# A change to a kernel

A Trainium2 kernel in Tile for eight cores. Each change is traced through the code before it is run; then its result is given, and at the end why.

## The inputs

From the reference program:

~~~python
D_MODEL = 1024
BATCH = 1
SEQ = 2048
DEPTH = 2
HEAD_DIM = 64
Q_HEADS = 8
KV_HEADS = 2
GROUP = Q_HEADS // KV_HEADS
ATTN_WIDTH = Q_HEADS * HEAD_DIM
KV_WIDTH = KV_HEADS * HEAD_DIM
WINDOW = 128
BLOCK = 128
POOL_WIDTH = D_MODEL - ATTN_WIDTH
POOL_WINDOWS = (2, 4, 8, 16)
POOL_GROUPS = len(POOL_WINDOWS)
POOL_GC = POOL_WIDTH // POOL_GROUPS
EVEN_IN = ATTN_WIDTH + 2 * KV_WIDTH + ATTN_WIDTH + POOL_WIDTH + POOL_WIDTH
EVEN_MIX = ATTN_WIDTH + POOL_WIDTH
CONV_WIDTH = D_MODEL
CONV_K = 31
ODD_IN = 3 * CONV_WIDTH
EPS = 1e-6
NEG = -1e30
N_EVEN = (DEPTH + 1) // 2
N_ODD = DEPTH // 2
kernel_name = "hybrid_swa_pool_conformer_sandwich"
_drawn_inputs = setup_float32
def setup_float32(seed: int = 0) -> dict:
    key = jax.random.key(0)
    ks = jax.random.split(key, 16)
    f32 = jnp.float32
    nrm = lambda k, shape, s: jax.random.normal(k, shape, f32) * s
    return {
        'x': nrm(ks[0], (BATCH, SEQ, D_MODEL), 1.0),
        'pre_norm': 1.0 + nrm(ks[1], (DEPTH, D_MODEL), 0.05),
        'post_norm': 1.0 + nrm(ks[2], (DEPTH, D_MODEL), 0.05),
        'a_w_in': nrm(ks[3], (N_EVEN, D_MODEL, EVEN_IN), D_MODEL ** -0.5),
        'a_sinks': nrm(ks[4], (N_EVEN, Q_HEADS), 0.5),
        'b_pool_w': nrm(ks[5], (N_EVEN, POOL_GROUPS, POOL_GC, POOL_GC), POOL_GC ** -0.5),
        'b_pool_scale': 1.0 + nrm(ks[6], (N_EVEN, POOL_WIDTH), 0.1),
        'ab_w_out': nrm(ks[7], (N_EVEN, EVEN_MIX, D_MODEL), EVEN_MIX ** -0.5),
        'c_w_in': nrm(ks[8], (N_ODD, D_MODEL, ODD_IN), D_MODEL ** -0.5),
        'c_dw_w': nrm(ks[9], (N_ODD, CONV_K, 1, CONV_WIDTH), CONV_K ** -0.5),
        'c_dw_b': nrm(ks[10], (N_ODD, CONV_WIDTH), 0.02),
        'c_ln_g': 1.0 + nrm(ks[11], (N_ODD, CONV_WIDTH), 0.05),
        'c_ln_b': nrm(ks[12], (N_ODD, CONV_WIDTH), 0.02),
        'c_w_out': nrm(ks[13], (N_ODD, CONV_WIDTH, D_MODEL), CONV_WIDTH ** -0.5),
    }
def setup_float32(seed=0):
    import zlib
    import numpy as np
    out = dict(_drawn_inputs(seed))
    spreads = {}
    factors = {'a_sinks': 4.598, 'c_ln_b': 4.863}
    for name, (base, spread) in spreads.items():
        noise = np.random.default_rng([zlib.crc32(name.encode()), seed]).standard_normal(out[name].shape)
        drawn = base * np.exp(spread * noise) if base else spread * noise
        out[name] = __import__('jax').numpy.asarray(drawn.astype(out[name].dtype))
    for name, factor in factors.items():
        out[name] = (out[name] * factor).astype(out[name].dtype)
    return out
def setup_inputs():
    return {k: jnp.asarray(v).astype(jnp.bfloat16) for k, v in setup_float32(0).items()}
~~~

## The kernel

This version passes the check below.

~~~python
import numpy as np
import ml_dtypes
import concourse.bass as bass
import concourse.tile as tile
from concourse import mybir
from concourse.libnrt import PhysicalAddress, logical_to_physical_core_id
from concourse.replica_groups import get_dma_mask_from_physical
BF = mybir.dt.bfloat16
F32 = mybir.dt.float32
AF = mybir.ActivationFunctionType
ALU = mybir.AluOpType
AX = mybir.AxisListType
D = 1024
EPS = 1e-6
NEG = -1e30
GROUPS = [list(range(8))]
def input_shard_spec():
    return {}
def _tables():
    bf = ml_dtypes.bfloat16
    ident = np.eye(128, dtype=np.float32)
    q = np.arange(128)[:, None]
    j = np.arange(128)[None, :]
    prev = (j > q)
    dist = np.where(prev, 128 + q - j, q - j).astype(np.float32)
    slopes = 2.0 ** (-8.0 * np.arange(1, 9) / 8)
    bias = np.stack([-s * dist for s in slopes], axis=1).reshape(128, 1024)
    lt = (q <= j).astype(np.float32)
    m32 = np.tile(np.eye(32, dtype=np.float32), (4, 1))
    ca = np.concatenate([ident, m32], axis=1)
    cb = np.concatenate([bias, np.tile(lt, (1, 4)), prev.astype(np.float32) * NEG], axis=1)
    pm = np.tile(prev, (1, 4)).astype(np.int16)
    percore = np.zeros((8, 128, 66), np.float32)
    for c in range(8):
        percore[c, :, 0] = 1.0 if c > 0 else 0.0
        percore[c, :, 1] = 0.0 if c > 0 else 1.0
        for g, w in enumerate((2, 4, 8, 16)):
            for t in range(16):
                cnt = min(w, t + 1) if c == 0 else w
                percore[c, :, 2 + g * 16 + t] = w / cnt
    return ca.astype(bf), cb.astype(bf), pm, percore
def kernel(tc, ins, outs):
    nc = tc.nc
    V, S, G, T = nc.vector, nc.scalar, nc.gpsimd, nc.tensor
    out = outs[0]
    ca_np, cb_np, pm_np, pc_np = _tables()
    ca_d = nc.inline_tensor(ca_np, "k_ca")
    cb_d = nc.inline_tensor(cb_np, "k_cb")
    pm_d = nc.inline_tensor(pm_np, "k_pm")
    pc_d = nc.inline_tensor(pc_np, "k_pc")
    NCB = cb_np.shape[1]
    x = ins["x"]
    pid = nc.partition_id()
    pidv = V.partition_id()
    from contextlib import ExitStack
    with ExitStack() as es:
        wp = es.enter_context(tc.sbuf_pool(name="wp", bufs=1))
        ps = es.enter_context(tc.psum_pool(name="ps", bufs=8))
        wk = es.enter_context(tc.sbuf_pool(name="wk", bufs=2))
        dp = es.enter_context(tc.tile_pool(name="dp", bufs=1, space=bass.MemoryType.DRAM))
        s0 = ExitStack()
        l0 = s0.enter_context(tc.sbuf_pool(name="l0", bufs=1))
        def bank(shape, dt=F32):
            return ps.tile(shape, dt, name="bank", tag="bank")
        wA = l0.tile([128, 8, 2304], BF, name="wA")
        wO = l0.tile([128, 8, D], BF, name="wO")
        xs = wp.tile([128, 3, D], BF, name="xs")
        ca = wp.tile([128, ca_np.shape[1]], BF, name="ca")
        nc.scalar.dma_start(out=ca[:], in_=ca_d[:, :])
        ident, m32 = ca[:, 0:128], ca[:, 128:160]
        rowsA = l0.tile([16, 128], BF, name="rowsA")
        nc.scalar.dma_start(out=rowsA[:], in_=ins["pre_norm"].rearrange("l (n p) -> (l n) p", p=128))
        for t in (2, 1):
            nc.sync.dma_start(out=xs[:, t, :], in_=x[0, bass.ds(pid * 256 + (t - 1) * 128, 128), :])
        nc.sync.dma_start(out=xs[:, 0, :], in_=x[0, bass.ds(((pid + 7) % 8) * 256 + 128, 128), :])
        aw = ins["a_w_in"][0].rearrange("(k p) n -> p k n", p=128)
        pc = wp.tile([128, 66], F32, name="pc")
        nc.sync.dma_start(out=pc[:], in_=pc_d[bass.ds(pid, 1), :, :].rearrange("o p f -> p (o f)"))
        nc.sync.dma_start(out=wA[:, :, 512:768], in_=aw[:, :, 512:768])
        dww = wp.tile([31, D], BF, name="dww")
        nc.sync.dma_start(out=dww[:], in_=ins["c_dw_w"][0, :, 0, :])
        nc.sync.dma_start(out=wA[:, :, 0:512], in_=aw[:, :, 0:512])
        cb = l0.tile([128, NCB], BF, name="cb")
        nc.sync.dma_start(out=cb[:], in_=cb_d[:, :])
        bias = cb[:, 0:1024].rearrange("p (h j) -> p h j", h=8)
        ltm = cb[:, 1024:1536]
        negp = cb[:, 1536:1664]
        pmk = l0.tile([128, 512], mybir.dt.int16, name="pmk")
        nc.sync.dma_start(out=pmk[:], in_=pm_d[:, :])
        sink = wp.tile([128, 8], BF, name="sink")
        nc.sync.dma_start(out=sink[:], in_=ins["a_sinks"][0:1, :].partition_broadcast(128))
        rowsB = l0.tile([28, 128], BF, name="rowsB")
        r0 = 0
        for src, n in ((ins["b_pool_scale"][0, :], 4), (ins["c_dw_b"][0, :], 8),
                       (ins["c_ln_g"][0, :], 8), (ins["c_ln_b"][0, :], 8)):
            nc.sync.dma_start(out=rowsB[r0:r0 + n, :], in_=src.rearrange("(n p) -> n p", p=128))
            r0 += n
        for lo, hi in ((1280, 1792), (1792, 2304), (768, 1280)):
            nc.sync.dma_start(out=wA[:, :, lo:hi], in_=aw[:, :, lo:hi])
        pw = l0.tile([128, 4, 128], BF, name="pw")
        nc.sync.dma_start(out=pw[:], in_=ins["b_pool_w"][0].rearrange("g c d -> c g d"))
        ow = ins["ab_w_out"][0]
        nc.sync.dma_start(out=wO[:, 4:8, :], in_=ow[512:1024, :].rearrange("(k p) n -> p k n", p=128))
        nc.sync.dma_start(out=wO[0:64, 0:4, :], in_=ow[0:256, :].rearrange("(k p) n -> p k n", p=64))
        nc.sync.dma_start(out=wO[64:128, 0:4, :], in_=ow[256:512, :].rearrange("(k p) n -> p k n", p=64))
        pgs = wp.tile([128, 2, D], BF, name="pgs")
        for l in range(2):
            nc.sync.dma_start(out=pgs[:, l, :], in_=ins["post_norm"][l:l + 1, :].partition_broadcast(128))
        wab = wp.tile([128, 8, 2048], BF, name="wab")
        wg = wp.tile([128, 8, 1024], BF, name="wg")
        cw = ins["c_w_in"][0].rearrange("(k p) n -> p k n", p=128)
        for lo in (1024, 0, 1536, 512):
            nc.sync.dma_start(out=wab[:, :, lo:lo + 512], in_=cw[:, :, lo:lo + 512])
        nc.sync.dma_start(out=wg[:], in_=cw[:, :, 2048:3072])
        junk = wp.tile([128, D], BF, name="junk")
        ones = wp.tile([128, 1], BF, name="ones")
        V.memset(ones[:], 1.0 / D)
        onesf = wp.tile([128, 128], F32, name="onesf")
        V.memset(onesf[:], 1.0)
        dum = wp.tile([128, 1], F32, name="dum")
        onesb = wp.tile([128, 128], BF, name="onesb")
        V.memset(onesb[:], 1.0)
        wT = l0.tile([128, 8, 32], BF, name="wT")
        V.memset(wT[:], 0.0)
        nhalf = wp.tile([128, 4], F32, name="nhalf")
        G.memset(nhalf[:], -0.5)
        def rstd_of(r, ss, more=0.0):
            G.tensor_scalar(r, ss, more, EPS, ALU.add, ALU.add)
            G.tensor_tensor(r, r, nhalf[:, 0:1], ALU.pow)
        ms = es.enter_context(tc.manual_schedule(engines={mybir.EngineType.PE, mybir.EngineType.Activation,
                                                          mybir.EngineType.DVE, mybir.EngineType.Pool}))
        S.activation(dum[:], onesf[:, 0:1], AF.Exp)
        warm = bank([128, 128])
        def warm_up(n):
            for _ in range(n):
                T.matmul(warm[:], onesb[:], onesb[:], start=True, stop=True)
        warm_up(36)
        vpa = bank([128, 16], BF)
        T.transpose(vpa[:], rowsA[:], ident[0:16, 0:16])
        pre = wp.tile([128, 16], F32, name="pre")
        g0, g1 = pre[:, 0:8], pre[:, 8:16]
        def to_features(xn, gvec, dst, c0):
            tp = bank([128, 8, 128], BF)
            for k in range(8):
                T.transpose(tp[:, k, :], xn[:, k * 128:(k + 1) * 128], ident)
            for k, m in ((0, 2), (2, 5)):
                V.tensor_tensor(dst[:, k:m, c0:c0 + 128], tp[:, k:m], gvec[:, k:m].unsqueeze(2).broadcast_to([128, m - k, 128]), ALU.mult)
            for k in range(5, 8):
                S.activation(dst[:, k, c0:c0 + 128], tp[:, k], AF.Copy, scale=gvec[:, k:k + 1])
        hT = l0.tile([128, 8, 384], BF, name="hT")
        ss0 = wp.tile([128, 4], F32, name="ss0")
        rs0 = wp.tile([128, 3], F32, name="rs0")
        S.activation(junk[:, 0:512], xs[:, 2, 0:512], AF.Square, scale=1.0 / 32, accum_out=ss0[:, 2:3])
        pooled = l0.tile([128, 4, 256], BF, name="pooled")
        V.tensor_tensor_reduce(pooled[:, 2:4].rearrange("p g s -> p (g s)"), xs[:, 2, 512:1024], xs[:, 2, 512:1024], 1.0 / D, 0.0, ALU.mult, ALU.add, ss0[:, 3:4])
        S.activation(junk[:], xs[:, 1, :], AF.Square, scale=1.0 / 32, accum_out=ss0[:, 1:2])
        S.activation(junk[:], xs[:, 0, :], AF.Square, scale=1.0 / 32, accum_out=ss0[:, 0:1])
        for t in (2, 1, 0):
            rstd_of(rs0[:, t:t + 1], ss0[:, t:t + 1], ss0[:, 3:4] if t == 2 else 0.0)
            if t == 0:
                G.tensor_tensor(rs0[:, 0:1], rs0[:, 0:1], pc[:, 0:1], ALU.mult)
        def normed(t):
            xn = wk.tile([128, D], BF, name="xn", tag="xn%d" % t, bufs=1)
            V.tensor_scalar(xn[:], xs[:, t, :], rs0[:, t:t + 1], None, ALU.mult)
            return xn
        xnB = normed(2)
        V.tensor_copy(pre[:], vpa[:])
        xnA = normed(1)
        warm_up(8)
        to_features(xnB, g0, hT, 256)
        warm_up(8)
        to_features(xnA, g0, hT, 128)
        KORD = (0, 1, 5, 2, 3, 4, 6, 7)
        def proj(ps_ap, w, rhs, c0, n):
            for k in KORD:
                T.matmul(ps_ap, w(k), rhs[:, k, c0:c0 + n], start=(k == 0), stop=(k == 7))
        def wcols(w, lo):
            return lambda k: w[:, k, lo:lo + 128]
        def proj_heads(ps_ap, lo, g, c0=128, n=256):
            for k in range(8):
                for b in range(2):
                    c = lo + 256 * b + 64 * g
                    T.matmul(ps_ap[64 * b:64 * b + 64], wA[:, k, c:c + 64], hT[:, k, c0:c0 + n],
                             start=(k == 0), stop=(k == 7))
        vs = l0.tile([128, 3, 128], BF, name="vs")
        vp = bank([128, 3, 128])
        def vproj(t):
            for k in range(8):
                T.matmul(vp[:, t], hT[:, k, t * 128:(t + 1) * 128], wA[:, k, 640:768], start=(k == 0), stop=(k == 7))
        vproj(2)
        vproj(1)
        to_features(normed(0), g0, hT, 0)
        cW = wp.tile([128, 32, 8, 32], BF, name="cW")
        wv = l0.tile([128, 8, 4, 8], BF, name="wv")
        def build_cw(ct):
            G.tensor_tensor(cW[:, ct * 4:ct * 4 + 4].rearrange("p g i c -> p (g i) c"),
                            m32.unsqueeze(1).broadcast_to([128, 32, 32]),
                            wv[:, ct].rearrange("p g i -> p (g i)").unsqueeze(2).broadcast_to([128, 32, 32]), ALU.mult)
        wtp = bank([128, 8, 32], BF)
        for ct in range(8):
            T.transpose(wtp[:, ct, 0:31], dww[:, ct * 128:(ct + 1) * 128], ident[0:31, 0:31])
        V.tensor_scalar(wT[:, :, 0:31], wtp[:, :, 0:31], 0.5, None, ALU.mult)
        nsink = wp.tile([128, 8], F32, name="nsink")
        V.tensor_scalar(nsink[:], sink[:], -1.0, None, ALU.mult)
        bias0 = l0.tile([128, 8, 128], BF, name="bias0")
        V.scalar_tensor_tensor(bias0[:], negp.unsqueeze(1).broadcast_to([128, 8, 128]), pc[:, 1:2],
                               bias, ALU.mult, ALU.add)
        qT = l0.tile([128, 4, 256], BF, name="qT")
        kT = l0.tile([128, 384], BF, name="kT")
        for gp in range(2):
            qp = bank([128, 2, 256])
            for e in range(2):
                proj_heads(qp[:, e], 0, 2 * gp + e)
            if gp == 0:
                S.mul(qT[:, 0:2], qp[:], 0.125)
                wvp = bank([128, 4, 8, 8])
                for gq in range(4):
                    for j in range(4):
                        T.matmul(wvp[32 * j:32 * j + 32, gq], ident[:, 32 * gq:32 * gq + 32], wT[:, :, 8 * j:8 * j + 8],
                                 start=True, stop=True)
                V.tensor_copy(wv[:], wvp[:].rearrange("p g c i -> p c g i"))
                for ct in range(3):
                    build_cw(ct)
            else:
                V.tensor_scalar(qT[:, 2:4], qp[:], 0.125, None, ALU.mult)
        kp = bank([128, 384])
        proj(kp[:], wcols(wA, 512), hT, 0, 384)
        S.copy(kT[:], kp[:])
        vproj(0)
        V.tensor_copy(vs[:], vp[:])
        vd = l0.tile([128, 2, 128], BF, name="vd")
        G.tensor_tensor(vd[:], vs[:, 1:3], vs[:, 0:2], ALU.subtract)
        vpb = bank([128, 28], BF)
        T.transpose(vpb[:], rowsB[:], ident[0:28, 0:28])
        vec = wp.tile([128, 28], F32, name="vec")
        V.tensor_copy(vec[:], vpb[:])
        psc, dwb, lng, lnb = vec[:, 0:4], vec[:, 4:12], vec[:, 12:20], vec[:, 20:28]
        def score_mm(qb, kvs=(0, 1)):
            bk = {kv: [bank([128, 4, 128]), bank([128, 4, 128])] for kv in kvs}
            for g in range(4):
                for n in range(2):
                    for kv in kvs:
                        r = slice(64 * kv, 64 * kv + 64)
                        c0 = 128 + qb * 128 - 128 * n
                        T.matmul(bk[kv][n][:, g], qT[r, g, qb * 128:qb * 128 + 128], kT[r, c0:c0 + 128], start=True, stop=True)
            return bk
        Ps = [l0.tile([128, 8, 128], BF, name="P%d" % i) for i in range(2)]
        def sm_max(qb, kv, bk):
            cur, prv = bk[kv]
            mrg = wk.tile([128, 4, 128], F32, name="mrg", tag="ptmp0")
            V.copy_predicated(cur[:], pmk[:].rearrange("p (g j) -> p g j", g=4), prv[:])
            nm = wk.tile([128, 4], F32, name="nm", tag="nm")
            for g in range(4):
                h = 4 * kv + g
                V.tensor_tensor_reduce(mrg[:, g], cur[:, g], bias0[:, h] if qb == 0 else bias[:, h], -1.0,
                                       nsink[:, h:h + 1], ALU.add, ALU.min, nm[:, g:g + 1])
            es_ = wk.tile([128, 4], F32, name="es", tag="es")
            V.tensor_tensor(es_[:], nm[:], nsink[:, 4 * kv:4 * kv + 4], ALU.subtract)
            return mrg, nm, es_
        def sm_exp(qb, kv, st_):
            mrg, nm, es_ = st_
            sm = wk.tile([128, 4], F32, name="sm", tag="sm")
            for g in range(4):
                S.activation(Ps[qb][:, 4 * kv + g], mrg[:, g], AF.Exp, scale=-1.0, bias=nm[:, g:g + 1], accum_out=sm[:, g:g + 1])
            S.activation(es_[:], es_[:], AF.Exp)
            return sm
        def sm_norm(qb, kv, st_, sm):
            es_ = st_[2]
            P = Ps[qb][:, 4 * kv:4 * kv + 4]
            V.tensor_tensor(sm[:], sm[:], es_[:], ALU.add)
            V.reciprocal(sm[:], sm[:])
            for g in range(4):
                V.tensor_scalar(P[:, g], P[:, g], sm[:, g:g + 1], None, ALU.mult)
        us = l0.tile([128, 4, 272], F32, name="us")
        sga = l0.tile([128, 4, 256], BF, name="sga")
        sgb = l0.tile([128, 4, 256], BF, name="sgb")
        mixT = l0.tile([128, 8, 256], BF, name="mixT")
        def u_mm(g):
            up = bank([128, 272])
            proj(up[:], wcols(wA, 1280 + 128 * g), hT, 112, 272)
            return up
        psum = l0.tile([128, 4, 272], F32, name="psum")
        def pool_sum(g):
            cur, w = us[:, g], 1
            for step in range(g + 1):
                nx = psum[:, g] if step == g else wk.tile([128, 272], F32, name="pl", tag="pl%d" % (step % 2), bufs=1)
                lo = 2 * w - 1
                G.tensor_tensor(nx[:, lo:272], cur[:, lo:272], cur[:, lo - w:272 - w], ALU.add)
                cur, w = nx, 2 * w
            G.tensor_tensor(cur[:, 16:32], cur[:, 16:32], pc[:, 2 + 16 * g:18 + 16 * g], ALU.mult)
        def pool_fin(g):
            V.scalar_tensor_tensor(pooled[:, g], psum[:, g, 16:272], 1.0 / (2 << g), us[:, g, 16:272], ALU.mult, ALU.subtract)
        def gate_pair(lo, i):
            gp = bank([128, 2, 256])
            for e in range(2):
                proj(gp[:, e], wcols(wA, lo + 128 * (2 * i + e)), hT, 128, 256)
            return gp
        def ga_tile(t):
            gp = bank([128, 4, 128])
            for g in range(4):
                proj_heads(gp[:, g], 768, g, 128 + 128 * t, 128)
            return gp
        def ga_ev(gp, t):
            S.activation(sga[:, :, 128 * t:128 * t + 128], gp[:], AF.Silu)
        def gate_ev(gp, dst, i):
            S.activation(dst[:, 2 * i:2 * i + 2], gp[:], AF.Silu)
        def att_tr(qb, kv):
            tp = bank([128, 4, 128], BF)
            for g in range(4):
                T.transpose(tp[:, g], Ps[qb][:, 4 * kv + g], ident)
            pa_ = wk.tile([128, 512], BF, name="pta", tag="pta")
            S.copy(pa_[:], tp[:].rearrange("p g j -> p (g j)"))
            pc_ = wk.tile([128, 512], BF, name="ptc", tag="ptc")
            V.tensor_tensor(pc_[:], pa_[:], ltm, ALU.mult)
            return pa_, pc_
        def att_pv(qb, pts):
            ya = bank([128, 4, 128])
            for n, w in ((0, vs[:, qb]), (1, vd[:, qb])):
                for kv in range(2):
                    yr = ya[64 * kv:64 * kv + 64].rearrange("p g j -> p (g j)")
                    T.matmul(yr, w[:, 64 * kv:64 * kv + 64], pts[kv][n][:], start=(n == 0), stop=(n == 1))
            return ya
        def att_mix(qb, ya):
            V.tensor_tensor(mixT[:, 0:4, qb * 128:(qb + 1) * 128], ya[:], sga[:, :, qb * 128:(qb + 1) * 128], ALU.mult)
        def out_part(yp, lhs, t, w, ks, first, last, n0=0):
            for n in range(n0, n0 + len(yp)):
                for k in ks:
                    T.matmul(yp[n - n0][:], lhs[:, k, t * 128:(t + 1) * 128], w[:, k, n * 512:(n + 1) * 512],
                             start=(first and k == ks[0]), stop=(last and k == ks[-1]))
        def banks2():
            return [bank([128, 512]), bank([128, 512])]
        def post(l, yp, resid, dst, act=False):
            sq = wk.tile([128, 4], F32, name="sq", tag="sq")
            tmp = []
            for n, p in enumerate(yp):
                w = p[:].shape[-1]
                c = sum(q[:].shape[-1] for q in yp[:n])
                S.activation(junk[:, 0:w], p[:], AF.Square, scale=1.0 / 32, accum_out=sq[:, n:n + 1])
                tm = wk.tile([128, 512], F32, name="ptmp", tag="ptmp%d" % (n % 2))[:, 0:w]
                V.tensor_tensor(tm, p[:], pgs[:, l, c:c + w], ALU.mult)
                tmp.append((tm, c, w))
                if act and n + 2 == len(yp):
                    G.tensor_scalar(sq[:, 3:4], sq[:, 0:1], EPS, None, ALU.add)
                    G.tensor_tensor(sq[:, 3:4], sq[:, 3:4], sq[:, 1:2], ALU.add)
                if n == 0:
                    yield
            if act:
                S.activation(sq[:, 3:4], sq[:, len(yp) - 1:len(yp)], AF.Sqrt, bias=sq[:, 3:4])
                V.reciprocal(sq[:, 3:4], sq[:, 3:4])
            else:
                rstd_of(sq[:, 3:4], sq[:, 0:1], sq[:, 1:2])
            yield
            if act:
                tm, c, w = tmp.pop()
                S.activation(tm, tm, AF.Copy, scale=sq[:, 3:4])
                G.tensor_tensor(dst[:, c:c + w], tm, resid[:, c:c + w], ALU.add)
            for tm, c, w in tmp:
                V.scalar_tensor_tensor(dst[:, c:c + w], tm, sq[:, 3:4], resid[:, c:c + w], ALU.mult, ALU.add)
        x1 = wp.tile([128, 2, D], F32, name="x1")
        h1T = wp.tile([128, 8, 256], BF, name="h1T")
        ss1 = wp.tile([128, 2, 4], F32, name="ss1")
        def boundary(t, yp):
            yield from post(0, yp, xs[:, t + 1], x1[:, t])
            q = ss1[:, t]
            for n in range(2):
                S.activation(junk[:, 0:512], x1[:, t, n * 512:(n + 1) * 512], AF.Square, scale=1.0 / 32,
                             accum_out=q[:, n:n + 1])
            rstd_of(q[:, 3:4], q[:, 0:1], q[:, 1:2])
            yield
            xn = wk.tile([128, D], BF, name="xn", tag="xn%d" % t, bufs=1)
            V.tensor_scalar(xn[:, 0:512], x1[:, t, 0:512], q[:, 3:4], None, ALU.mult)
            S.activation(xn[:, 512:1024], x1[:, t, 512:1024], AF.Copy, scale=q[:, 3:4])
            yield
            to_features(xn, g1, h1T, t * 128)
        LO, HI = (0, 1, 2, 3), (4, 5, 6, 7)
        b1 = score_mm(1)
        up = [u_mm(0), u_mm(1)]
        b0 = score_mm(0, (0,))
        s10 = sm_max(1, 0, b1)
        S.copy(us[:, 0], up[0][:])
        e10 = sm_exp(1, 0, s10)
        S.copy(us[:, 1], up[1][:])
        s11 = sm_max(1, 1, b1)
        pool_sum(0)
        pool_sum(1)
        up = [u_mm(2), u_mm(3)]
        e11 = sm_exp(1, 1, s11)
        sm_norm(1, 0, s10, e10)
        S.copy(us[:, 2], up[0][:])
        S.copy(us[:, 3], up[1][:])
        pool_sum(2)
        pool_sum(3)
        for ct in range(3, 8):
            build_cw(ct)
        s00 = sm_max(0, 0, b0)
        e00 = sm_exp(0, 0, s00)
        b0 = score_mm(0, (1,))
        sm_norm(1, 1, s11, e11)
        s01 = sm_max(0, 1, b0)
        gb0 = gate_pair(1792, 0)
        t1 = [att_tr(1, 0), att_tr(1, 1)]
        e01 = sm_exp(0, 1, s01)
        S.activation(dum[:], onesf[:, 0:1], AF.Silu)
        pool_fin(0)
        pool_fin(1)
        pool_fin(2)
        gb1 = gate_pair(1792, 1)
        gate_ev(gb0, sgb, 0)
        gate_ev(gb1, sgb, 1)
        sm_norm(0, 0, s00, e00)
        gaB = ga_tile(1)
        ga_ev(gaB, 1)
        ya1 = att_pv(1, t1)
        pool_fin(3)
        yp = [bank([128, 2, 256]), bank([128, 2, 256])]
        for g in range(4):
            T.matmul(yp[g // 2][:, g % 2], pw[:, g], pooled[:, g], start=True, stop=True)
        for g in range(4):
            V.scalar_tensor_tensor(mixT[:, 4 + g], yp[g // 2][:, g % 2], psc[:, g:g + 1], sgb[:, g], ALU.mult, ALU.mult)
        att_mix(1, ya1)
        sm_norm(0, 1, s01, e01)
        ypB = banks2()
        out_part(ypB, mixT, 1, wO, HI, True, False)
        t0 = [att_tr(0, 0), att_tr(0, 1)]
        out_part(ypB, mixT, 1, wO, LO, False, True)
        gaA = ga_tile(0)
        bB = boundary(1, ypB)
        next(bB)
        next(bB)
        ga_ev(gaA, 0)
        ya0 = att_pv(0, t0)
        ypA = banks2()
        out_part(ypA, mixT, 0, wO, HI, True, False)
        next(bB)
        att_mix(0, ya0)
        next(bB)
        out_part(ypA[0:1], mixT, 0, wO, LO, False, True)
        for _ in bB:
            pass
        out_part(ypA[1:2], mixT, 0, wO, LO, False, True, 1)
        bA = boundary(0, ypA)
        s0.close()
        l1 = es.enter_context(tc.sbuf_pool(name="l1", bufs=1, reuse_waits="tile"))
        wD = l1.tile([128, 8, D], BF, name="wD")
        nc.sync.dma_start(out=wD[:], in_=ins["c_w_out"][0].rearrange("(k p) n -> p k n", p=128))
        glu = l1.tile([128, 8, 264], BF, name="glu")
        G.memset(glu[:, :, 256:264], 0.0)
        def ab(ct, c0, n):
            bk = bank([128, 2, n])
            proj(bk[:, 0], wcols(wab, 1024 + 128 * ct), h1T, c0, n)
            proj(bk[:, 1], wcols(wab, 128 * ct), h1T, c0, n)
            th = wk.tile([128, n], BF, name="th", tag="th")
            S.activation(th[:], bk[:, 0], AF.Tanh, scale=0.5)
            V.scalar_tensor_tensor(glu[:, ct, c0:c0 + n], th[:], 1.0, bk[:, 1], ALU.add, ALU.mult)
        snd = l1.tile([128, 8, 32], BF, name="snd")
        rcv = l1.tile([128, 8, 8, 32], BF, name="rcv")
        gd = dp.tile([D, 264], BF, name="gd")
        G4 = l1.tile([128, 32, 288], BF, name="G4")
        gdr = gd[:].rearrange("(t g c) s -> c t g s", t=4, g=8)
        def bounce(cp):
            (G if cp == 2 else S).dma_start(out=gd[cp * 256:(cp + 1) * 256, :].rearrange("(t p) s -> p t s", p=128),
                        in_=glu[:, 2 * cp:2 * cp + 2, :])
            for j in range(4):
                nc.sync.dma_start(out=G4[32 * j:32 * j + 32, cp * 8:cp * 8 + 8, 30 - 8 * j:287 - 8 * j],
                                  in_=gdr[:, cp, :, 0:257])
        next(bA)
        next(bA)
        ab(0, 128, 128)
        next(bA)
        with tc.collective(replica_groups=GROUPS, shared_outs=[rcv[:]], sems=1) as cc:
            ab(1, 128, 128)
            ab(2, 128, 128)
            next(bA)
            for ct in range(3, 7):
                ab(ct, 128, 128)
            for _ in bA:
                pass
            ab(7, 128, 128)
            V.tensor_copy(snd[:], glu[:, :, 224:256])
            inc = cc.remote_dma_broadcast_einops(rcv[:].rearrange("p r c s -> p r (c s)"), snd[:].rearrange("p c s -> p (c s)"),
                                                 remote_sem=cc.sems[0], repeat="R p f -> S p R f")
            for ct in range(4):
                ab(ct, 0, 128)
                if ct % 2:
                    bounce(ct // 2)
            cc.wait_inc(cc.sems[0], inc, acquire=[rcv[:]])
        hal = l1.tile([128, 8, 32], BF, name="hal")
        V.tensor_scalar(hal[:], rcv[:, bass.ds((pidv + 7) % 8, 1)].rearrange("p o c s -> p (o c) s"), pc[:, 0:1], None, ALU.mult)
        G4h = G4[:].rearrange("p (t q) s -> p t q s", q=4)
        def halo(gq):
            for j in range(4):
                V.tensor_copy(G4h[32 * j:32 * j + 32, :, gq, 0:30 - 8 * j], hal[32 * gq:32 * gq + 32, :, 8 * j + 2:32])
        halo(0)
        ab(4, 0, 128)
        halo(1)
        ab(5, 0, 128)
        bounce(2)
        halo(2)
        ab(6, 0, 128)
        halo(3)
        ab(7, 0, 128)
        bounce(3)
        evs = [l1.tile([128, 8, D], BF, name="evA")[:],
               wab[:, 0:4, :].rearrange("p k n -> p (k n)").rearrange("p (r f) -> p r f", r=8)]
        cc = es.enter_context(tc.collective(replica_groups=GROUPS, shared_outs=evs, sems=14))
        sg = l1.tile([128, 8, 256], BF, name="sg")
        def gate(h, t, es_=range(4), gp=None):
            gp = gp or bank([128, 4, 128])
            for e in es_:
                proj(gp[:, e], wcols(wg, 128 * (4 * h + e)), h1T, 128 * t, 128)
            return gp
        def gate_out(gp, h, t):
            S.activation(sg[:, 4 * h:4 * h + 4, 128 * t:128 * t + 128], gp[:], AF.Silu)
        cf = l1.tile([128, 8, 256], BF, name="cf")
        csq = l1.tile([128, 8, 256], BF, name="csq")
        def conv(ct):
            cp = bank([128, 256])
            for i in range(8):
                for gq in range(4):
                    T.matmul(cp[32 * gq:32 * gq + 32, :], cW[:, ct * 4 + gq, i, :], G4[:, ct * 4 + gq, i:i + 256],
                             start=(i == 0), stop=(i == 7))
            V.tensor_scalar(cf[:, ct], cp[:], dwb[:, ct:ct + 1], None, ALU.add)
            S.activation(csq[:, ct], cp[:], AF.Square, bias=dwb[:, ct:ct + 1])
        def stats(ct):
            for t in range(2):
                for n, src in enumerate((cf, csq)):
                    T.matmul(st[:, 2 * t + n:2 * t + n + 1], src[:, ct, t * 128:(t + 1) * 128], ones[:],
                             start=(ct == 0 and t == 0 and n == 0), stop=(ct == 7 and t == 1 and n == 1))
        g01 = gate(0, 1, (0, 1))
        for ct in range(8):
            conv(ct)
        st = bank([128, 4])
        for ct in range(7):
            stats(ct)
        gate(0, 1, (2, 3), g01)
        gate_out(g01, 0, 1)
        stats(7)
        g11 = gate(1, 1)
        gate_out(g11, 1, 1)
        stv = st[:].rearrange("p (t n) -> p n t", n=2)
        mu = wp.tile([128, 2], F32, name="mu")
        V.tensor_copy(mu[:], stv[:, 0])
        var = wp.tile([128, 2], F32, name="var")
        V.tensor_tensor(var[:], mu[:], mu[:], ALU.mult)
        V.tensor_tensor(var[:], stv[:, 1], var[:], ALU.subtract)
        V.tensor_scalar(var[:], var[:], 0.0, EPS, ALU.max, ALU.add)
        rl = wp.tile([128, 2], F32, name="rl")
        for t in (1, 0):
            G.tensor_tensor(rl[:, t:t + 1], var[:, t:t + 1], nhalf[:, 0:1], ALU.pow)
        nmr = wp.tile([128, 2], F32, name="nmr")
        RB = l1.tile([128, 2, 256], BF, name="RB")
        rbp = bank([128, 2, 256])
        def rb_dg(t):
            dgs = []
            for n, src in enumerate((rl, nmr)):
                if n == 1:
                    V.scalar_tensor_tensor(nmr[:, t:t + 1], mu[:, t:t + 1], -1.0, rl[:, t:t + 1], ALU.mult, ALU.mult)
                dg = wk.tile([128, 128], BF, name="dg", tag="dg")
                V.tensor_scalar(dg[:], ident, src[:, t:t + 1], None, ALU.mult)
                dgs.append(dg)
            return dgs
        def rb_mm(t, dgs):
            for n in range(2):
                T.matmul(rbp[:, n, t * 128:(t + 1) * 128], onesb[:], dgs[n][:], start=True, stop=True)
        def rb_copy(t):
            V.tensor_copy(RB[:, :, t * 128:(t + 1) * 128], rbp[:, :, t * 128:(t + 1) * 128])
        rb_mm(1, rb_dg(1))
        rb_copy(1)
        yT = l1.tile([128, 8, 256], BF, name="yT")
        obs = [l1.tile([128, D], BF, name="ob%d" % t) for t in range(2)]
        orr = out[0].rearrange("(r t p) d -> p t r d", t=2, p=128)
        RG = tuple((r,) for r in range(1, 8))
        def send(t, sems):
            for arm in tc.SwitchCoreId([mybir.EngineType.Pool], n=256):
                me = arm.logical % 8
                def phys(r):
                    return logical_to_physical_core_id(arm.logical - me + r, arm.node_id_4)
                def mask(r):
                    return get_dma_mask_from_physical(phys(r), phys(0))
                if me == 0:
                    cc.wait_entry_barrier(synchronizes=[evs[t]])
                    for sem, rs in zip(sems, RG):
                        cc.wait_inc(sem, sum(bin(mask(r)).count("1") for r in rs),
                                    acquire=[evs[t][:, rs[0]:rs[-1] + 1]])
                else:
                    dst = PhysicalAddress.from_phys(phys(0), node_id=arm.node_id_4)
                    sem = next(sm for sm, rs in zip(sems, RG) if me in rs)
                    cc.remote_dma(evs[t][:, me], obs[t][:], remote_sem=sem, pid=dst.pnc, routing_id=dst.rid,
                                  dma_engine_mask=mask(me))
        zs = {}
        def z_of(t, h, es_=(0, 4)):
            c = slice(128 * t, 128 * t + 128)
            if (t, h) not in zs:
                zs[t, h] = wk.tile([128, 512], BF, name="z", tag=("pta", "ptc")[h])[:].rearrange("p (c s) -> p c s", c=4)
            z = zs[t, h][:, es_[0]:es_[1]]
            q, n = slice(4 * h + es_[0], 4 * h + es_[1]), es_[1] - es_[0]
            V.tensor_tensor(z, cf[:, q, c], RB[:, 0:1, c].broadcast_to([128, n, 128]), ALU.mult)
            V.tensor_tensor(z, z, RB[:, 1:2, c].broadcast_to([128, n, 128]), ALU.add)
        def z_silu(t, h):
            for e in range(4):
                ct = 4 * h + e
                S.activation(zs[t, h][:, e], zs[t, h][:, e], AF.Silu, bias=lnb[:, ct:ct + 1], scale=lng[:, ct:ct + 1])
        def y_mul(t, h, e, n):
            c, q = slice(128 * t, 128 * t + 128), slice(4 * h + e, 4 * h + e + n)
            V.tensor_tensor(yT[:, q, c], zs[t, h][:, e:e + n], sg[:, q, c], ALU.mult)
        z_of(1, 0, (0, 2))
        z_of(1, 0, (2, 4))
        z_silu(1, 0)
        z_of(1, 1, (0, 2))
        y_mul(1, 0, 0, 2)
        z_of(1, 1, (2, 4))
        z_silu(1, 1)
        g00 = gate(0, 0)
        gate_out(g00, 0, 0)
        ypB = banks2()
        def outB(n, ct):
            T.matmul(ypB[n][:], yT[:, ct, 128:256], wD[:, ct, n * 512:(n + 1) * 512], start=(ct == 0), stop=(ct == 7))
        for ct in range(2):
            for n in range(2):
                outB(n, ct)
        dg0 = rb_dg(0)
        rb_mm(0, dg0)
        y_mul(1, 0, 2, 2)
        for ct in range(2, 4):
            for n in range(2):
                outB(n, ct)
        y_mul(1, 1, 0, 2)
        rb_copy(0)
        z_of(0, 0, (0, 2))
        y_mul(1, 1, 2, 2)
        z_of(0, 0, (2, 4))
        z_silu(0, 0)
        z_of(0, 1)
        for n in range(2):
            for ct in range(4, 8):
                outB(n, ct)
        g10 = gate(1, 0)
        pB = post(1, ypB, x1[:, 1], obs[1])
        next(pB)
        y_mul(0, 0, 0, 4)
        next(pB)
        z_silu(0, 1)
        gate_out(g10, 1, 0)
        for _ in pB:
            pass
        y_mul(0, 1, 0, 4)
        S.activation(dum[:], onesf[:, 0:1], AF.Sqrt)
        ypA = [bank([128, 512]), bank([128, 256]), bank([128, 256])]
        for ks in (LO, HI):
            for p, c, w in ((ypA[0], 0, 512), (ypA[1], 512, 256), (ypA[2], 768, 256)):
                for k in ks:
                    T.matmul(p[:], yT[:, k, 0:128], wD[:, k, c:c + w], start=(k == 0), stop=(k == 7))
        send(1, cc.sems[0:7])
        for _ in post(1, ypA, x1[:, 0], obs[0], True):
            pass
        send(0, cc.sems[7:14])
        with tc.If(pid == 0):
            for t in (1, 0):
                nc.sync.dma_start(out=orr[:, t, 0], in_=obs[t][:])
                for r in (1, 2, 4, 5, 6, 3, 7):
                    nc.sync.dma_start(out=orr[:, t, r], in_=evs[t][:, r])
~~~

## The check

Each version is built for the chip and then run in the instruction-level simulator with its race detector on. The run must end, and the outputs must be finite and agree with the reference within bounds. A version can fail by a data race, a semaphore race, a deadlock, NaN or inf, wrong values, a read of memory that it has not written, or a refusal by the build. The simulator fills memory that was never written with NaN and refuses most reads of bytes that still belong to an earlier tile. Tile gives a tile its slot at its first write; tiles of one tag take their slots in the order in which the code first writes them, while other ready work may be reordered; a deadlock over slots is found when the kernel is built.

## Change 1, to the kernel above

~~~diff
--- before.py
+++ after.py
@@ -113,7 +113,7 @@
             nc.sync.dma_start(out=wab[:, :, lo:lo + 512], in_=cw[:, :, lo:lo + 512])
         nc.sync.dma_start(out=wg[:], in_=cw[:, :, 2048:3072])
         junk = wp.tile([128, D], BF, name="junk")
-        ones = wp.tile([128, 1], BF, name="ones")
+        ones = wp.tile([128, 128], BF, name="ones")
         V.memset(ones[:], 1.0 / D)
         onesf = wp.tile([128, 128], F32, name="onesf")
         V.memset(onesf[:], 1.0)
@@ -511,8 +511,9 @@
             return gp
         def gate_out(gp, h, t):
             S.activation(sg[:, 4 * h:4 * h + 4, 128 * t:128 * t + 128], gp[:], AF.Silu)
-        cf = l1.tile([128, 8, 256], BF, name="cf")
-        csq = l1.tile([128, 8, 256], BF, name="csq")
+        cs = l1.tile([128, 8, 2, 256], BF, name="cs")
+        cf, csq = cs[:, :, 0], cs[:, :, 1]
+        acc = l1.tile([128, 2, 512], BF, name="acc")
         def conv(ct):
             cp = bank([128, 256])
             for i in range(8):
@@ -520,52 +521,38 @@
                     T.matmul(cp[32 * gq:32 * gq + 32, :], cW[:, ct * 4 + gq, i, :], G4[:, ct * 4 + gq, i:i + 256],
                              start=(i == 0), stop=(i == 7))
             V.tensor_scalar(cf[:, ct], cp[:], dwb[:, ct:ct + 1], None, ALU.add)
-            S.activation(csq[:, ct], cp[:], AF.Square, bias=dwb[:, ct:ct + 1])
-        def stats(ct):
-            for t in range(2):
-                for n, src in enumerate((cf, csq)):
-                    T.matmul(st[:, 2 * t + n:2 * t + n + 1], src[:, ct, t * 128:(t + 1) * 128], ones[:],
-                             start=(ct == 0 and t == 0 and n == 0), stop=(ct == 7 and t == 1 and n == 1))
+            if ct == 7:
+                V.tensor_tensor(csq[:, ct], cf[:, ct], cf[:, ct], ALU.mult)
+            else:
+                S.activation(csq[:, ct], cp[:], AF.Square, bias=dwb[:, ct:ct + 1])
+        def csv(ct):
+            return cs[:, ct].rearrange("p n s -> p (n s)")
         g01 = gate(0, 1, (0, 1))
         for ct in range(8):
             conv(ct)
-        st = bank([128, 4])
-        for ct in range(7):
-            stats(ct)
+            if ct == 2:
+                V.tensor_tensor(acc[:, 0], csv(0), csv(1), ALU.add)
+            if ct == 4:
+                V.tensor_tensor(acc[:, 1], csv(2), csv(3), ALU.add)
+                V.tensor_tensor(acc[:, 0], acc[:, 0], acc[:, 1], ALU.add)
+            if ct == 6:
+                V.tensor_tensor(acc[:, 1], csv(4), csv(5), ALU.add)
+        st = bank([128, 2, 256])
+        for n, src in enumerate((acc[:, 0], acc[:, 1], csv(6), csv(7))):
+            T.matmul(st[:].rearrange("p n s -> p (n s)"), ones[:], src, start=(n == 0), stop=(n == 3))
         gate(0, 1, (2, 3), g01)
         gate_out(g01, 0, 1)
-        stats(7)
         g11 = gate(1, 1)
-        gate_out(g11, 1, 1)
-        stv = st[:].rearrange("p (t n) -> p n t", n=2)
-        mu = wp.tile([128, 2], F32, name="mu")
-        V.tensor_copy(mu[:], stv[:, 0])
-        var = wp.tile([128, 2], F32, name="var")
-        V.tensor_tensor(var[:], mu[:], mu[:], ALU.mult)
-        V.tensor_tensor(var[:], stv[:, 1], var[:], ALU.subtract)
-        V.tensor_scalar(var[:], var[:], 0.0, EPS, ALU.max, ALU.add)
-        rl = wp.tile([128, 2], F32, name="rl")
-        for t in (1, 0):
-            G.tensor_tensor(rl[:, t:t + 1], var[:, t:t + 1], nhalf[:, 0:1], ALU.pow)
-        nmr = wp.tile([128, 2], F32, name="nmr")
-        RB = l1.tile([128, 2, 256], BF, name="RB")
-        rbp = bank([128, 2, 256])
-        def rb_dg(t):
-            dgs = []
-            for n, src in enumerate((rl, nmr)):
-                if n == 1:
-                    V.scalar_tensor_tensor(nmr[:, t:t + 1], mu[:, t:t + 1], -1.0, rl[:, t:t + 1], ALU.mult, ALU.mult)
-                dg = wk.tile([128, 128], BF, name="dg", tag="dg")
-                V.tensor_scalar(dg[:], ident, src[:, t:t + 1], None, ALU.mult)
-                dgs.append(dg)
-            return dgs
-        def rb_mm(t, dgs):
-            for n in range(2):
-                T.matmul(rbp[:, n, t * 128:(t + 1) * 128], onesb[:], dgs[n][:], start=True, stop=True)
-        def rb_copy(t):
-            V.tensor_copy(RB[:, :, t * 128:(t + 1) * 128], rbp[:, :, t * 128:(t + 1) * 128])
-        rb_mm(1, rb_dg(1))
-        rb_copy(1)
+        mu = l1.tile([128, 256], BF, name="mu")
+        var = l1.tile([128, 256], F32, name="var")
+        rl = l1.tile([128, 256], BF, name="rl")
+        def ln_mean(t):
+            c = slice(128 * t, 128 * t + 128)
+            V.tensor_copy(mu[:, c], st[:, 0, c])
+            V.tensor_tensor(var[:, c], mu[:, c], mu[:, c], ALU.mult)
+            V.tensor_tensor(var[:, c], st[:, 1, c], var[:, c], ALU.subtract)
+            V.tensor_scalar(var[:, c], var[:, c], 0.0, EPS, ALU.max, ALU.add)
+            G.tensor_tensor(rl[:, c], var[:, c], nhalf[:, 0:1].broadcast_to([128, 128]), ALU.pow)
         yT = l1.tile([128, 8, 256], BF, name="yT")
         obs = [l1.tile([128, D], BF, name="ob%d" % t) for t in range(2)]
         orr = out[0].rearrange("(r t p) d -> p t r d", t=2, p=128)
@@ -588,14 +575,14 @@
                     cc.remote_dma(evs[t][:, me], obs[t][:], remote_sem=sem, pid=dst.pnc, routing_id=dst.rid,
                                   dma_engine_mask=mask(me))
         zs = {}
-        def z_of(t, h, es_=(0, 4)):
+        def z_mean(t, h):
             c = slice(128 * t, 128 * t + 128)
-            if (t, h) not in zs:
-                zs[t, h] = wk.tile([128, 512], BF, name="z", tag=("pta", "ptc")[h])[:].rearrange("p (c s) -> p c s", c=4)
-            z = zs[t, h][:, es_[0]:es_[1]]
-            q, n = slice(4 * h + es_[0], 4 * h + es_[1]), es_[1] - es_[0]
-            V.tensor_tensor(z, cf[:, q, c], RB[:, 0:1, c].broadcast_to([128, n, 128]), ALU.mult)
-            V.tensor_tensor(z, z, RB[:, 1:2, c].broadcast_to([128, n, 128]), ALU.add)
+            zs[t, h] = wk.tile([128, 512], BF, name="z", tag=("pta", "ptc")[h])[:].rearrange("p (c s) -> p c s", c=4)
+            V.tensor_tensor(zs[t, h], cf[:, 4 * h:4 * h + 4, c], mu[:, c].unsqueeze(1).broadcast_to([128, 4, 128]), ALU.subtract)
+        def z_scale(t, h, es_=(0, 4)):
+            z, n = zs[t, h][:, es_[0]:es_[1]], es_[1] - es_[0]
+            c = slice(128 * t, 128 * t + 128)
+            V.tensor_tensor(z, z, rl[:, c].unsqueeze(1).broadcast_to([128, n, 128]), ALU.mult)
         def z_silu(t, h):
             for e in range(4):
                 ct = 4 * h + e
@@ -603,46 +590,45 @@
         def y_mul(t, h, e, n):
             c, q = slice(128 * t, 128 * t + 128), slice(4 * h + e, 4 * h + e + n)
             V.tensor_tensor(yT[:, q, c], zs[t, h][:, e:e + n], sg[:, q, c], ALU.mult)
-        z_of(1, 0, (0, 2))
-        z_of(1, 0, (2, 4))
+        ln_mean(1)
+        z_mean(1, 0)
+        z_mean(1, 1)
+        z_scale(1, 0, (0, 2))
+        z_scale(1, 0, (2, 4))
         z_silu(1, 0)
-        z_of(1, 1, (0, 2))
+        gate_out(g11, 1, 1)
+        z_scale(1, 1)
         y_mul(1, 0, 0, 2)
-        z_of(1, 1, (2, 4))
         z_silu(1, 1)
-        g00 = gate(0, 0)
-        gate_out(g00, 0, 0)
         ypB = banks2()
         def outB(n, ct):
             T.matmul(ypB[n][:], yT[:, ct, 128:256], wD[:, ct, n * 512:(n + 1) * 512], start=(ct == 0), stop=(ct == 7))
-        for ct in range(2):
+        y_mul(1, 0, 2, 2)
+        ln_mean(0)
+        y_mul(1, 1, 0, 2)
+        z_mean(0, 0)
+        y_mul(1, 1, 2, 2)
+        z_mean(0, 1)
+        z_scale(0, 0)
+        z_silu(0, 0)
+        z_scale(0, 1)
+        for ct in range(4):
             for n in range(2):
                 outB(n, ct)
-        dg0 = rb_dg(0)
-        rb_mm(0, dg0)
-        y_mul(1, 0, 2, 2)
-        for ct in range(2, 4):
-            for n in range(2):
-                outB(n, ct)
-        y_mul(1, 1, 0, 2)
-        rb_copy(0)
-        z_of(0, 0, (0, 2))
-        y_mul(1, 1, 2, 2)
-        z_of(0, 0, (2, 4))
-        z_silu(0, 0)
-        z_of(0, 1)
         for n in range(2):
             for ct in range(4, 8):
                 outB(n, ct)
+        g00 = gate(0, 0)
         g10 = gate(1, 0)
         pB = post(1, ypB, x1[:, 1], obs[1])
         next(pB)
-        y_mul(0, 0, 0, 4)
         next(pB)
         z_silu(0, 1)
-        gate_out(g10, 1, 0)
+        gate_out(g00, 0, 0)
         for _ in pB:
             pass
+        y_mul(0, 0, 0, 4)
+        gate_out(g10, 1, 0)
         y_mul(0, 1, 0, 4)
         S.activation(dum[:], onesf[:, 0:1], AF.Sqrt)
         ypA = [bank([128, 512]), bank([128, 256]), bank([128, 256])]
~~~

### Trace

1. The hunks, in diff order:
   - `ones` grows from [128,1] to [128,128] bf16.
   - `cf` and `csq` become views of one tile `cs` [128,8,2,256]; `acc` [128,2,512] bf16 is new.
   - `conv(7)` squares on DVE. `stats` gives way to DVE pre-sums at ct = 2, 4, 6 and four matmuls into `st` [128,2,256].
   - `mu`, `var`, `rl` become [128,256] tiles in `l1`, filled by `ln_mean(t)`. `RB`, `rbp`, `nmr` and tag `dg` go.
   - `z_of` splits into `z_mean` and `z_scale`, still on tags `pta`/`ptc`.
   - The tail is reordered: `gate_out(g11)`, `gate(0,0)`, `gate_out(g00)`, `gate_out(g10)`, `y_mul(0,0)` and `outB` move.

2. Views. `cs[:, :, 0]` is [128,8,256] with a row step of 512 elements, and `cf[:, ct]` is [128,256] dense. `csv(ct)` joins dims n and s, with steps 256 and 1, into 512 contiguous columns: cf in 0–255, csq in 256–511. Every later dim stays inside the partition row, and `csv(7)` ends at element 4096, the tile's end.

3. Are the pre-sums complete, each column once? At ct=2, `acc0 = cs0+cs1`. At ct=4, `acc1 = cs2+cs3`, then `acc0 += acc1`, giving 0–3. At ct=6, `acc1 = cs4+cs5`. The matmul list `acc[:, 0], acc[:, 1], csv(6), csv(7)` covers 0–3, 4–5, 6 and 7. The rewrite of `acc1` at ct=6 follows its read at ct=4 on DVE, and Tile tracks that WAR. `csv(1)` needs the ACT square of `conv(1)`, a traced read of `cs`. All eight column groups have writers earlier in the program.

4. Statistics matmul. `ones` is K=128 by M=128 with value 1/1024; the moving operand is 128×512 bf16; the output is 512 fp32 = 2048 bytes, exactly one bank. `start=(n == 0)` covers the full bank and `stop=(n == 3)` closes. Each output partition holds the sum over 128 channel lanes divided by D; summed over eight ct it is the channel mean. `st[:, 0]` is the mean and `st[:, 1]` the mean square, along positions and repeated on all partitions. The Trainium skill's PSUM page gives a bank 512 fp32 columns and says first_mm clears the whole bank's bits; no other group sits in `st`'s bank, so nothing can be cleared mid-group.

5. Does `g01`, half filled before the convs, suffer? It has its own tile. Its e=2 and e=3 groups start with bits cleared, but e=0 and e=1 are finished and their data remains. Closed by `gate(0, 1, (2, 3), g01)`, which writes only `gp[:, 2]` and `gp[:, 3]`.

6. PSUM slots, eight of tag `bank`. During the convs `g01` is held while the `cp` tiles come and go; `cp` of ct=7 is now freed by DVE alone. At `st`: `g01`, `st`, plus recent `cp` tiles whose readers precede. At `g11`: `g01`, `st`, `g11`. `g11` is released by `gate_out(g11, 1, 1)`, after `z_silu(1, 0)`, whose chain needs only `st`. `st` ends at `ln_mean(0)`, before the first `outB`. Then `ypB` 2, `g00` 1, `g10` 1, `ypA` 3 make at most seven even with `ypB` alive. No new tile needs a slot whose last reader comes later in program order.

7. `ln_mean` for t=1, columns 128–255: copy PSUM to bf16 `mu`; `var = mu*mu` into fp32; `st[:,1] - var` has one PSUM input, within VectorE's limit of one; then max 0 plus 1e-6. Pool raises SBUF `var` to -0.5, with `nhalf[:, 0:1]` stretched by a zero step to 128, into bf16 `rl`. GpSimd touches no PSUM here. `build_cw` in the same code gives Pool tensor_tensor a broadcast input and a bf16 output. The argument is at least 1e-6, so no NaN. t=0 uses columns 0–127, disjoint.

8. Precision. `acc` rounds sums of two to four values to bf16, at about 2^-9 relative and unbiased; the matmul averages over 128 lanes in fp32. Bf16 `mu` errs by a small fraction of a mean much smaller than the spread. Bf16 `rl` gives at most about 0.2–0.4%; the old `RB` was bf16 as well and held both rstd and the shift. `conv(7)` squares rounded `cf` instead of `cp+dwb`, a difference of the same size. Could cancellation in `E[x²]-mu²` amplify it? Only if the mean dominated; conv outputs over 1024 independently weighted channels have mean near zero. No visible loss of accuracy.

9. z algebra: old z = cf·rl − mu·rl; new z = (cf − mu)·rl. `mu[:, c].unsqueeze(1).broadcast_to([128, 4, 128])` and the same for `rl` match shapes; in-place `z_scale` overlaps exactly. DVE inputs all start at partition 0, so the quadrant rule is not touched. `z_silu` still applies `lng` and `lnb` afterwards.

10. Order of reads in the tail:
    - `y_mul(1,0,…)` reads `sg` h=0,t=1 from `gate_out(g01)`, done. `y_mul(1,1,…)` reads `gate_out(g11)`, placed after `z_silu(1, 0)` and before these.
    - `z_scale(0,0)` follows `ln_mean(0)` and `z_mean(0,0)`.
    - `outB` ct 0–7 reads `yT` columns 128–255, all four `y_mul(1,…)` earlier.
    - `y_mul(0,0,0,4)` moved below `gate_out(g00, 0, 0)`; the old place, above it, would have read unwritten `sg`. `y_mul(0,1)` follows `gate_out(g10)`.

    Each unordered read suspected here has its writer earlier in the trace, and Tile adds the wait.

11. Tag slots: `pta` takes zs(1,0) then zs(0,0), `ptc` zs(1,1) then zs(0,1), each with `bufs=2`. Older `att_tr` tiles ended with `att_pv`. `z_mean(0,0)` may be written while zs(1,0) lives, in the other slot.

12. Space. Rough sum in bytes: wp 94,072, wk 20,736 without `dg`, l0 95,488: about 210,300 against about 212,800. The wk loss of 512 outweighs the gain in `ones` (254 raw), so the l0 peak falls. l1 is now about 85,100 (acc 2048, mu 512, var 1024, rl 512, minus RB 1024), under l0's 95,488. `evA` and `rcv` precede the new tiles, so remote destinations do not move.

13. Removed names `RB`, `rbp`, `nmr`, `stv`, `dg`: no printed line still uses them. The waits they carried served only their own data. Semaphores, `send` and the collectives are untouched.

14. No fault was found. The riskiest new access is the moved `sg` read in `y_mul(0, 0, 0, 4)`, closed by the preceding `gate_out(g00, 0, 0)`; next is the Pool pow with a broadcast exponent, supported by the `build_cw` form. The forecast is that the version passes.

Verdict before the run: it passes the check (chance of passing: 88 in 100).

### Result

The version passed the check.

## Why change 1 passed

A near version read memory that it had not written, or went out of bounds:

~~~text
concourse.bass_interp.WorkerFailure: Worker process crashed during simulation: 1 (exit code 1), 2 (exit code 1), 3 (exit code 1), 4 (exit code 1), 5 (exit code 1), 6 (exit code 1), 7 (exit code 1), 8 (exit code 1)
Worker 1 raised RuntimeError: Attempt to read data for sbuf tensor yT_1718 (id: 122) accessed memory that's potentially conflicting with
- P1_448 (line 247, id: 46)
(The other workers' errors are in this exception's `raised`, and on stderr.)
~~~

From that version to this one:

~~~diff
--- before.py
+++ after.py
@@ -604,10 +604,4 @@
         def outB(n, ct):
             T.matmul(ypB[n][:], yT[:, ct, 128:256], wD[:, ct, n * 512:(n + 1) * 512], start=(ct == 0), stop=(ct == 7))
-        for ct in range(4):
-            for n in range(2):
-                outB(n, ct)
-        for n in range(2):
-            for ct in range(4, 8):
-                outB(n, ct)
         y_mul(1, 0, 2, 2)
         ln_mean(0)
@@ -619,4 +613,10 @@
         z_silu(0, 0)
         z_scale(0, 1)
+        for ct in range(4):
+            for n in range(2):
+                outB(n, ct)
+        for n in range(2):
+            for ct in range(4, 8):
+                outB(n, ct)
         g00 = gate(0, 0)
         g10 = gate(1, 0)
~~~

The deciding rule is how Tile tracks accesses. It orders them in the order the code traces them, so a read traced before its write gets no wait on that write.

`outB(n, ct)` reads `yT[:, ct, 128:256]`. The passing version traces all four writers first: `y_mul(1, 0, 0, 2)`, `y_mul(1, 0, 2, 2)`, `y_mul(1, 1, 0, 2)` and `y_mul(1, 1, 2, 2)`, covering ct 0–1, 2–3, 4–5 and 6–7. Both `outB` loops follow `z_scale(0, 1)`, so each matmul waits for its operand.

The near version put both loops before `y_mul(1, 0, 2, 2)`, when only ct 0 and 1 were written. ct 2 to 7 of columns 128–255 had no writer yet. `yT` sits in `l1`, which reuses the space of `l0` after `s0.close()`, and `Ps[1]` (name `P1`) lived there.

That fits the message: a read of `yT_1718` conflicting with `P1_448`. It names the tensors but no instruction; the matmul of `outB` at ct 2 is the likely first reader. On a chip those matmuls would take stale bytes (not run).

In the original kernel the same loops were split between the `y_mul` calls, each after its writer.

The trace in hindsight. Step 10 decided it: "all four `y_mul(1,…)` earlier" closes exactly the read that broke in the near version. Step 14 names `y_mul(0, 0, 0, 4)` as the riskiest access, while the near run broke at `yT`.

False step: 12, "wk 20,736". It leaves out tag `th`, 256 bytes in two slots, so wk without `dg` is 21,248 and the total 210,808 before padding, still below about 212,800. The last sentence of step 12 is not shown either: wp and wk change size, so the start of `l1`, and with it `rcv` and `evA`, may shift; every core runs the same program, so the cores still agree on the addresses.

Step 8 rests on an estimate of the conv means. The pass settles that accuracy for these inputs, as well as the slots, the space and the Pool power with a broadcast exponent in the simulator.

To carry over. When a reorder moves matmuls that read a tile filled piece by piece, list each piece's writer and check that it is traced before the first read of that piece, above all in a pool that reuses a closed pool's space.
